# A change to a kernel

A Trainium2 kernel in raw Bass. Each change is traced through the code before it is run; then its result is given, and at the end why.

## The inputs

From the reference program:

~~~python
D_MODEL = 2048
BATCH = 1
SEQ = 256
DEPTH = 2
MIX_WIDTH = D_MODEL
HEAD_DIM = 128
ATTN_WIDTH = MIX_WIDTH // 2
N_HEADS = ATTN_WIDTH // HEAD_DIM
POOL_WIDTH = MIX_WIDTH - ATTN_WIDTH
POOL_WINDOWS = (2, 4, 8, 16)
N_POOL_GROUPS = len(POOL_WINDOWS)
POOL_GROUP = POOL_WIDTH // N_POOL_GROUPS
IN_WIDTH = 3 * ATTN_WIDTH + POOL_WIDTH
DILATED_CONFIGS = ((128, 1), (512, 4), (2048, 16))
Q_BLOCK = 64
ROPE_DIM = HEAD_DIM // 4
ROPE_THETA = 500000.0
D_FF = 4 * D_MODEL
EPS = 1e-6
NEG_BIG = -1e30
kernel_name = "hybrid_dilated_attn_multiscale_pool_encoder"
_drawn_inputs = setup_inputs
def setup_inputs(seed: int = 0) -> dict:
    key = jax.random.key(seed)
    ks = jax.random.split(key, 16)
    f32 = jnp.float32
    def gain(k, n):
        return 1.0 + 0.05 * jax.random.normal(k, (DEPTH, n), f32)
    x = jax.random.normal(ks[0], (BATCH, SEQ, D_MODEL), f32)
    positions = jnp.broadcast_to(jnp.arange(SEQ, dtype=jnp.int32), (BATCH, SEQ))
    return {
        "x": x,
        "positions": positions,
        "g_mix_pre": gain(ks[1], D_MODEL),
        "w_in": jax.random.normal(ks[2], (DEPTH, D_MODEL, IN_WIDTH), f32) * D_MODEL ** -0.5,
        "g_attn_out": gain(ks[3], ATTN_WIDTH),
        "w_pool": jax.random.normal(ks[4], (DEPTH, N_POOL_GROUPS, POOL_GROUP, POOL_GROUP), f32) * POOL_GROUP ** -0.5,
        "pool_scale": 1.0 + 0.1 * jax.random.normal(ks[5], (DEPTH, POOL_WIDTH), f32),
        "g_pool_out": gain(ks[6], POOL_WIDTH),
        "w_out": jax.random.normal(ks[7], (DEPTH, MIX_WIDTH, D_MODEL), f32) * MIX_WIDTH ** -0.5,
        "g_mix_post": gain(ks[8], D_MODEL),
        "g_ffn_pre": gain(ks[9], D_MODEL),
        "w_up": jax.random.normal(ks[10], (DEPTH, D_MODEL, D_FF), f32) * D_MODEL ** -0.5,
        "w_down": jax.random.normal(ks[11], (DEPTH, D_FF, D_MODEL), f32) * D_FF ** -0.5,
        "g_ffn_post": gain(ks[12], D_MODEL),
    }
def setup_inputs(seed=0):
    import zlib
    import numpy as np
    out = dict(_drawn_inputs(seed))
    spreads = {}
    factors = {}
    for name, (base, spread) in spreads.items():
        noise = np.random.default_rng([zlib.crc32(name.encode()), seed]).standard_normal(out[name].shape)
        drawn = base * np.exp(spread * noise) if base else spread * noise
        out[name] = __import__('jax').numpy.asarray(drawn.astype(out[name].dtype))
    for name, factor in factors.items():
        out[name] = (out[name] * factor).astype(out[name].dtype)
    return out
~~~

## The kernel

This version passes the check below. Parts that the changes do not touch are left out, as marked.

~~~python
import numpy as np
import concourse.bass as bass
from concourse import mybir
F32 = mybir.dt.float32
F32R = mybir.dt.float32r
I32 = mybir.dt.int32
ALU = mybir.AluOpType
ACT = mybir.ActivationFunctionType
AX = mybir.AxisListType
P = 128
D = 2048
SEQ = 256
DEPTH = 2
T = SEQ // P
HALF_W = D // 2
# ... lines 16 to 18 left out
D_FF = 4 * D
# ... lines 20 to 23 left out
CH = 512
KT = D // P
PAIRS = 4
FF_GROUPS = D_FF // D
UNITS_A = 8
CHUNKS = D // CH
HU_B1 = 2 * UNITS_A
HU_B2 = HU_B1 + CHUNKS
HU_F = HU_B2 + CHUNKS
HU_GROUP = 4 * CHUNKS
# ... lines 34 to 36 left out
ACC_F = ACC_B2 + CHUNKS
# ... lines 38 to 50 left out
COL_X1, COL_P, COL_A, COL_POST1, COL_X2, COL_POST2 = 0, 2, 4, 6, 8, 10
# ... lines 52 to 62 left out
RING = 2 * PAIRS
RAW = PAIRS
XG_SLOTS = 2
T_INIT = POST_LAYER // 2
SLOTS = 2 * RING
# ... lines 68 to 93 stand in the diff
    return l * (8 * FF_GROUPS - 2) + g * 8 + u * 2 + b - 2
def wide_done(l, g):
    return l * FF_GROUPS + g + 1
def trunc_bits(v, bits):
    m, e = np.frexp(v)
    return float(np.ldexp(np.trunc(np.ldexp(m, bits)), int(e) - bits))
def build(nc, x_in, positions, g_mix_pre, w_in, g_attn_out, w_pool, pool_scale, g_pool_out,
          w_out, g_mix_post, g_ffn_pre, w_up, w_down, g_ffn_post, out):
    top = [((nc.sbuf_base + 31) // 32) * 32]
    def region(nbytes):
        at = top[0]
        top[0] += (nbytes + 31) // 32 * 32
# ... lines 106 to 113 left out
    kept_sums = at("kept_sums", [P, T, SHARED, CH], F32, r_x)
    x_kept = nc.dram_tensor("x_kept", (DEPTH, T, P, D), F32, kind="Internal").ap()
    raw = own("raw", [P, RAW, 2 * CH])
# ... lines 117 to 140 left out
    acc = at("acc", [P, T, D], F32, r_acc)
# ... lines 142 to 188 left out
    rstd = own("rstd", [P, 12])
# ... lines 190 to 196 left out
    rt = [at(f"rt{n}", [P, T, ROPE // 2], F32, r_top + 4 * n * T * ROPE // 2) for n in range(6)]
    rt_i = at("rt_i", [P, T, ROPE // 2], I32, r_top + 4 * 6 * T * ROPE // 2)
    freq = at("freq", [P, ROPE // 2], F32, r_top + 4 * 7 * T * ROPE // 2)
    pos_f = at("pos_f", [P, T], F32, r_top + 4 * 7 * T * ROPE // 2 + 2 * ROPE)
# ... lines 201 to 209 stand in the diff
    ones_made, warm_done = sem("ones_made"), sem("warm_done")
    x_loaded = [sem(f"x_loaded{n}") for n in range(2 * CHUNKS)]
    raw_loaded = [sem(f"raw_loaded{p}") for p in range(RAW)]
    side_loaded = [sem(f"side_loaded{p}") for p in range(RAW)]
# ... lines 214 to 217 left out
    hi_made, lo_made, w_used = sem("hi_made"), sem("lo_made"), sem("w_used")
    acc_done = sem("acc_done")
    acc_free = [sem(f"acc_free{t}") for t in range(T)]
# ... lines 221 to 228 left out
    third_done = sem("third_done")
    s_step, s_hi_made, s_lo_made = sem("s_step"), sem("s_hi_made"), sem("s_lo_made")
    t_step, t_third = sem("t_step"), sem("t_third")
    t_hi_made, t_lo_made, t_used = sem("t_hi_made"), sem("t_lo_made"), sem("t_used")
    shared_free, q_step = sem("shared_free"), sem("q_step")
# ... lines 234 to 256 left out
    def c_cols(c):
        return slice(c * CH, (c + 1) * CH)
# ... lines 259 to 271 left out
    def result_stands(eng, t, result, hu):
        if t == 0:
            eng.wait_ge(acc_done, result + 1)
        else:
            eng.wait_ge(w_used, RING + PAIRS * hu + PAIRS)
    with nc.Block() as block:
        @block.sync
        def _(sp):
# ... lines 280 to 283 left out
            def load_half(w, l, row, col, hu, which=range(PAIRS), after=0):
                for p in which:
                    sp.wait_ge(lo_made, (hu - after) * PAIRS + p + 1)
                    src = w[ld(l, 1), ld(row + p * 2 * P, 2 * P), ld(col, CH)]
                    sp.dma_start(raw[:, p, :].rearrange("p (k c) -> p k c", k=2),
                                 src.rearrange("a (k p) c -> p (a k) c", p=P)
                                 ).then_inc(raw_loaded[p], 16)
            def load_side(l, row, col, p):
                src = w_down[ld(l, 1), ld(row + p * 2 * P, 2 * P), ld(col, CH)]
                sp.dma_start(raw_side[:, p, :].rearrange("p (k c) -> p k c", k=2),
# ... lines 294 to 298 left out
            def load_post_row(g, l):
                src = g[ld(l, 1), :].to_broadcast([P, D])
                sp.dma_start(post_row[:, :], src).then_inc(post_row_loaded, 16)
            def load_wide(l, g, q, hu):
                j = pair_at(g, q)
                for i in range(SLOTS):
                    p = i % PAIRS
                    sp.wait_ge(lo_made, (hu + i // PAIRS) * PAIRS + p + 1)
                    src = w_down[ld(l, 1), ld(g * D + K_ORDER[q][i] * P, P), ld(j * 2 * CH, 2 * CH)]
                    sp.dma_start(raw[:, p, :], src.rearrange("a p c -> p (a c)")
                                 ).then_inc(raw_loaded[p], 16)
            def load_group(l, g, last=False):
                hu = l * HU_LAYER + HU_F + g * HU_GROUP
                with sp.Fori(0, CHUNKS) as u:
                    load_unit(w_up, l, 0, g * D + u * CH, hu + u * 2)
                load_wide(l, g, 0, hu + 2 * CHUNKS)
                if not last:
                    load_wide(l, g, 1, hu + 2 * CHUNKS + PAIR_HALVES)
                    return
                low = g * D + HALF_W
                for p in range(PAIRS):
                    load_half(w_down, l, g * D, 2 * CH, hu + 12, (p,))
                    sp.wait_ge(w_used, RING + PAIRS * (hu + 2 * CHUNKS))
                    load_side(l, low, 2 * CH, p)
                load_half(w_down, l, g * D, 3 * CH, hu + 14, after=1)
                for p in range(PAIRS):
                    sp.wait_ge(lo_made, (hu + 14) * PAIRS + p + 1)
# ... lines 326 to 337 left out
            sp.wait_ge(raw_used, 1)
# ... lines 339 to 348 left out
            for l in range(DEPTH):
# ... lines 350 to 353 left out
                sp.wait_ge(acc_done, l * ACC_LAYER + 1)
                sp.wait_ge(post_ready, T_INIT + l * POST_LAYER)
                if l > 0:
                    sp.wait_ge(last_ready, l * LAST_LAYER)
# ... lines 358 to 363 left out
                sp.wait_ge(pooled_ready, l * 8 + 8)
# ... lines 365 to 373 left out
            for t in range(T):
                for c in range(CHUNKS):
                    sp.wait_ge(x_ready, 16 * DEPTH + t * CHUNKS + c + 1)
                    sp.dma_start(out_rows[t][:, c_cols(c)], x[:, t, c_cols(c)]).then_inc(stored, 16)
            sp.wait_ge(stored, 16 * T * CHUNKS)
        @block.tensor
        def _(pe):
            def pair(t, p, hu, half, hi, lo, k0, bank, first, last, result):
                slot = half * PAIRS + p
                begin, end = first and p == 0, last and p == PAIRS - 1
                if begin:
                    pe.wait_ge(acc_free[t], result + 1)
# ... lines 386 to 395 left out
                if t == 1:
                    mm.then_inc(w_used, 1)
                elif end:
                    mm.then_inc(acc_done, 1)
# ... lines 400 to 407 left out
            def turned_unit(hu, result, before=None):
                for n in range(4):
                    b, half = n % 2, n // 2
                    if half == 0:
                        pe.wait_ge(acc_free[b], result + 1)
                    for p in range(PAIRS):
# ... lines 414 to 429 left out
                        if b == 1:
                            mm.then_inc(w_used, 1)
                    if (b, half) == (0, 1):
                        mm.then_inc(acc_done, 1)
# ... lines 434 to 452 left out
            pe.sem_inc(w_used, RING)
            for n in range(2):
                pe.sem_inc(acc_free[n], 1)
# ... lines 456 to 488 left out
            for t in range(T):
                pe.wait_ge(acc_free[t], 1)
            pe.wait_ge(raw_loaded[0], 16)
# ... lines 492 to 498 left out
            pe.sem_inc(w_used, 1)
# ... lines 500 to 511 left out
            for l in range(DEPTH):
# ... lines 513 to 589 left out
                def mix_values(c):
                    if c == 0:
                        for t in range(T):
                            pe.wait_ge(acc_free[t], a0 + 8 + 1)
# ... lines 594 to 658 left out
                def turn_f(t):
                    pe.wait_ge(f_ready, l * 32 + t + 1)
                    for j in range(4):
                        tr = pe.transpose(t_bank[t][:, h_cols(j)], act_f[:, t, h_cols(j)],
                                          ident[:, :])
                    tr.then_inc(tb_done[t], 1)
                def three(bank, xh, xl, wh, wl, start, stop):
                    pe.matmul(bank, xh, in_turn(wh), start=start, stop=False)
                    pe.matmul(bank, xh, in_turn(wl), start=False, stop=False)
                    return pe.matmul(bank, xl, in_turn(wh), start=False, stop=stop)
                def bank_free(t, c, q, result):
                    pe.wait_ge(acc_free[t], result + (c if q else 1))
                def seven(g, q, n, hu, result):
                    i = SEVEN_AT[q][n]
# ... lines 673 to 679 stand in the diff
                    sh, sl = s_hi[n], s_lo[n]
# ... lines 681 to 687 stand in the diff
                    three(ssa_bank[:, :], sh[:, 2, :], sl[:, 2, :], w_hi[:, s0, right],
                          w_lo[:, s0, right], begin, end)
                    three(t_bank[0][:, :], f_hi[:, k0, early], f_lo[:, k0, early], w_hi[:, s0, left],
# ... lines 691 to 699 stand in the diff
                        bank_free(0, 0, q, result)
                    mm = three(acc_pair[0][:, 0, :], f_hi[:, k1, early], f_lo[:, k1, early],
                               w_hi[:, s1, left], w_lo[:, s1, left], first, closing)
                    if closing:
                        mm.then_inc(acc_done, 2)
                    if first:
                        bank_free(0, 1, q, result)
                    three(acc_pair[0][:, 1, :], sh[:, 3, :], sl[:, 3, :], w_hi[:, s1, right],
                          w_lo[:, s1, right], first, closing).then_inc(w_used, 1)
                    if first:
                        bank_free(1, 0, q, result)
# ... lines 711 to 717 stand in the diff
                        slot, kt = i % RING, K_ORDER[q][i]
                        if i in SEVEN_AT[q]:
                            seven(g, q, SEVEN_AT[q].index(i), hu, result)
                        if i - i % 2 in SEVEN_AT[q]:
                            continue
# ... lines 723 to 725 left out
                        for t in range(T):
                            for c in range(2):
                                begin = i == 2 and (t, c) == (1, 1)
# ... lines 729 to 734 left out
                                if (t, c) == (1, 1):
                                    mm.then_inc(w_used, 1)
                                elif i == SLOTS - 1 and t == 0:
                                    mm.then_inc(acc_done, 1)
                                elif i == SLOTS - 1:
                                    mm.then_inc(third_done, 1)
                def group(g, first, last):
# ... lines 742 to 756 left out
                    def down_last(n, p):
                        if (n, p) in ((2, 3), (3, 2), (3, 3)) and l < DEPTH - 1:
                            pe.wait_ge(shared_free, shared_done(l, FF_GROUPS - 1))
# ... lines 760 to 769 left out
        def _(act):
            def split_hi(hu, half, which=range(PAIRS)):
                for p in which:
                    act.wait_ge(raw_loaded[p], hu * 16 + 16)
                    act.wait_ge(w_used, hu * PAIRS + p + 1)
                    act.copy(w_hi[:, half * PAIRS + p, :], raw[:, p, :]).then_inc(hi_made, 1)
            def side_hi(n, hu, which=range(PAIRS)):
                for p in which:
                    act.wait_ge(side_loaded[p], 16 * n + 16)
                    act.sem_inc(raw_loaded[p], 16)
                    act.wait_ge(w_used, hu * PAIRS + p + 1)
                    act.copy(w_hi[:, PAIRS + p, :], raw_side[:, p, :]).then_inc(hi_made, 1)
# ... lines 782 to 787 left out
            def stationary_hi(i, dst, slot, k):
                act.wait_ge(xg_ready, i + 1)
                act.copy(dst, xg[:, slot, :].rearrange("p (k n) -> p k n", k=k)).then_inc(st_hi, 1)
# ... lines 791 to 807 left out
            def activate(l, t):
                result_stands(act, t, l * ACC_LAYER + ACC_F, l * HU_LAYER + HU_F + 1)
                act.activation(halves(act_f[:, t, :]), put_back(acc_bank[t]), ACT.Relu
                               ).then_inc(acc_free[t], 1)
                act.wait_ge(acc_free[t], 1 + l * ACC_LAYER + ACC_F + 1)
# ... lines 813 to 824 left out
            def take_proj(l, u, t):
                act.wait_ge(rstd_ready, T + l * RS_LAYER + RS_X1 + t + 1)
                result_stands(act, t, l * ACC_LAYER + u, l * HU_LAYER + u * 2 + 1)
                act.mul(halves(proj_out(u, t)), put_back(acc_bank[t]), rstd[:, COL_X1 + t:COL_X1 + t + 1]
                        ).then_inc(acc_free[t], 1)
# ... lines 830 to 833 left out
            def h_first(t):
                act.wait_ge(h_f_ready, t + 1)
                act.copy(h_hi[:, 0:4, h_cols(t)], h_f[:, t, :, :]).then_inc(h_hi_made, 2)
# ... lines 837 to 842 left out
            act.copy(warm[:, :], ones[:, :]).then_inc(warm_done, 1)
# ... lines 844 to 867 left out
            for l in range(DEPTH):
# ... lines 869 to 883 left out
                act.copy(rstd_row[:, :], o_bank[:, 0:SEQ]).then_inc(row_ready, 1)
# ... lines 885 to 931 left out
                def take_qk(c):
                    for e in range(2):
                        act.wait_ge(tb_done[e], l * TB_LAYER + TB_QK + 2 * c + 1)
                        act.copy(qk_hi[:, e, :], t_bank[e][:, :]).then_inc(qk_hi_made, 1)
# ... lines 936 to 956 left out
                def take_mix(t, c):
                    act.wait_ge(rstd_ready, T + l * RS_LAYER + RS_P + 1)
                    result_stands(act, t, a0 + ACC_B1 + c, hu0 + HU_B1 + c)
                    act.mul(halves(acc[:, t, c_cols(c)]), put_back(acc_bank[t]),
                            rstd[:, COL_P + t:COL_P + t + 1]).then_inc(acc_free[t], 1)
                for c in range(CHUNKS):
# ... lines 963 to 967 left out
                    act.activation(o_sq[:, :], o_bank[:, :], ACT.Square).then_inc(o_squared, 1)
# ... lines 969 to 980 left out
                def post_square(base, n, result, t, c):
                    act.wait_ge(acc_free[t], 1 + result + 1)
# ... lines 983 to 1008 left out
                def take_half(g, u, b):
# ... lines 1010 to 1015 left out
                    act.copy(act_f[:, b, :].rearrange("p (k a n) -> p k a n", k=2, a=2),
                             acc_pair[b][:, :, SEQ:].rearrange("p k (n a) -> p k a n", a=2)
                             ).then_inc(half_taken, 1)
                def turned_hi(g, u, b):
                    act.wait_ge(acc_free[b], 1 + a0 + ACC_F + g * 8 + u + 1)
                    act.activation(act_f[:, b, :], act_f[:, b, :], ACT.Relu).then_inc(relu_made, 1)
                    act.wait_ge(relu_made, turned_no(l, g, u, b) + 1)
                    act.activation(act_f[:, b, :], act_f[:, b, :], ACT.Square).then_inc(f_ready, 1)
                    act.wait_ge(f_ready, l * 32 + g * 8 + u * 2 + b + 1)
                    act.copy(f_part(f_hi, u, b),
# ... lines 1026 to 1032 stand in the diff
                    if i in SEVEN_AT[q]:
                        act.wait_ge(t_third, seven_no(l, g, q, SEVEN_AT[q].index(i)) + 1)
                    split_hi(hu, i // PAIRS % 2, (i % PAIRS, i % PAIRS + 1))
                def wide_hi(g, q, begin, end=SLOTS):
                    for i in range(begin, end, 2):
                        two_hi(g, q, i)
                        if i in SEVEN_AT[q]:
                            sums_hi(g, q, SEVEN_AT[q].index(i))
# ... lines 1041 to 1049 stand in the diff
                    hu = hu0 + HU_F + 2 * CHUNKS + PAIR_HALVES * q
                    act.wait_ge(rstd_ready, T + l * RS_LAYER + RS_X2 + T)
                    for t in range(T):
                        for c in range(2):
                            if q == 0 and t == 0:
                                act.wait_ge(acc_done, result + c + 1)
                            elif q == 0 and c == 0:
                                act.wait_ge(third_done, wide_done(l, 0))
                            elif q == 0 or (t, c) == (0, 1):
                                act.wait_ge(w_used, RING + PAIRS * (hu + PAIR_HALVES))
# ... lines 1060 to 1066 stand in the diff
                def sums_hi(g, q, n):
# ... lines 1068 to 1074 stand in the diff
                    if u == 2:
                        split_hi(hu + 2, 0, (0, 1))
                        s_rest(g, 1)
                        split_hi(hu + 2, 0, (2, 3))
# ... lines 1079 to 1085 left out
                    if (u, 0) in SEVEN_UNIT:
                        s_rest(g, SEVEN_UNIT.index((u, 0)))
                    split_hi(hu + 3, 1, (3,))
                    turned_hi(g, u, 1)
                def last_unit(g):
                    u = CHUNKS - 1
                    two_hi(g, 0, 0)
                    sums_hi(g, 0, 0)
                    two_hi(g, 0, 2)
                    s_rest(g, 3)
                    take_half(g, u, 0)
# ... lines 1097 to 1107 stand in the diff
                        h_first_unit(l, 1, hu)
                        split_hi(hu + 2, 0)
                        f_chunk_hi(0)
# ... lines 1111 to 1128 left out
                    else:
                        for u in range(CHUNKS):
                            if last and u == CHUNKS - 1:
                                act.wait_ge(q_step, 16 * l + 8)
                                act.dma_start(x[:, 0, :], x_kept[l, 0]).then_inc(x_back[0], 16)
# ... lines 1134 to 1140 stand in the diff
                            first_shared(g)
                        two_hi(g, 1, 2)
                        if first:
                            first_sums(0)
                        wide_hi(g, 1, 4)
                        split_hi(hu + 16, 0, (0, 1))
                        if first:
                            first_sums(1)
                        split_hi(hu + 16, 0, (2, 3))
# ... lines 1150 to 1156 stand in the diff
                        act.dma_start(bias[:, :, :], bias_kept).then_inc(tables_back, 16)
                        act.dma_start(over_count[:, :, :], over_kept).then_inc(tables_back, 16)
                    side_hi(2 * l, hu + 13)
                    split_hi(hu + HU_GROUP - 2, 0)
                    side_hi(2 * l + 1, hu + HU_GROUP - 1)
# ... lines 1162 to 1172 left out
                    if l < DEPTH - 1:
# ... lines 1174 to 1177 left out
                        act.wait_ge(lo_made, (hu + HU_GROUP) * PAIRS + RAW)
# ... lines 1179 to 1187 left out
        def _(dve):
# ... lines 1189 to 1205 left out
            def add_posts(l, h, which):
                for i in which:
# ... lines 1208 to 1222 left out
                    dve.scalar_tensor_tensor(x[:, t, c_cols(c)], part,
                                             rstd[:, col:col + 1], x[:, t, c_cols(c)],
                                             ALU.mult, ALU.add).then_inc(x_ready, 1)
            def last_gain(l, h, t, result):
                c = CHUNKS - 1
                dve.wait_ge(post_row_loaded, l * 32 + 16 * (2 - h))
                dve.wait_ge(acc_free[t], 1 + result + 1)
                dve.tensor_tensor(xg[:, POST_SLOT[h, t, c], :], acc[:, t, c_cols(c)],
                                  post_row[:, c_cols(c)], ALU.mult).then_inc(last_ready, 1)
# ... lines 1232 to 1278 left out
            dve.memset(rstd[:, :], 1.0).then_inc(setup_done, 1)
# ... lines 1280 to 1282 left out
            dve.tensor_copy(gain[:, G_MIX:G_MIX + KT], s_bank[0][:, 0:KT]).then_inc(gain_ready, 1)
# ... lines 1284 to 1338 left out
            def other_gains():
# ... lines 1340 to 1352 left out
                dve.tensor_tensor(gains_half[:, 1, 0:DEPTH, :], half_rows(1),
                                  gains_half[:, 2, 0:DEPTH, :], ALU.mult).then_inc(gains_ready, 1)
# ... lines 1355 to 1359 left out
            for l in range(DEPTH):
# ... lines 1361 to 1382 left out
                def turned_u(pos, b):
                    g = 2 * (pos - 1) + b
                    result_stands(dve, b, a0 + pos, hu0 + 2 * pos + 1)
                    dve.tensor_reduce(u_t[:, 2 * g:2 * g + 2, EDGE:EDGE + SEQ].rearrange(
# ... lines 1387 to 1389 left out
                                      AX.X, ALU.add).then_inc(acc_free[b], 1)
                def pool_rows(g):
                    u = u_t[:, 2 * g:2 * g + 2, :]
                    inner = u[:, :, EDGE:EDGE + SEQ]
                    dve.wait_ge(acc_free[g % 2], 1 + a0 + 1 + g // 2 + 1)
# ... lines 1395 to 1447 left out
                for t in range(T):
                    dve.wait_ge(acc_free[t], 1 + a0 + 6)
# ... lines 1450 to 1456 left out
                    for n, (a, b) in enumerate(((x1, cs), (x2, sn), (x2, cs), (x1, sn))):
                        dve.tensor_tensor(rope_tmp[:, n], a, b, ALU.mult).then_inc(rope_step, 1)
# ... lines 1459 to 1486 left out
                dve.tensor_scalar(mean_sq[:, COL_P:COL_P + 2], ssa_bank[:, T:2 * T],
                                  1.0 / HALF_W, EPS, ALU.mult, ALU.add).then_inc(mean_ready, 1)
# ... lines 1489 to 1494 left out
                def masked_scores(c):
                    for e in range(2):
# ... lines 1497 to 1500 left out
                        dve.scalar_tensor_tensor(
                            probs[:, e].rearrange("p t n -> p (t n)"), s_bank[e][:, :],
                            float(P) ** -0.5, bias[:, :, :].rearrange("p t n -> p (t n)"),
                            ALU.mult, ALU.add).then_inc(score_ready, 1)
# ... lines 1505 to 1507 left out
                def normalised(c):
                    for e in range(2):
# ... lines 1510 to 1515 left out
                        dve.tensor_scalar(probs[:, e, 1, :], probs[:, e, 1, :], rden[:, h, 1:2],
                                          None, ALU.mult).then_inc(prob_ready, 1)
# ... lines 1518 to 1542 left out
                def mixed(t, c):
                    result_stands(dve, t, a0 + ACC_B2 + c, hu0 + HU_B2 + c)
                    dst = halves(acc[:, t, c_cols(c)])
                    dve.scalar_tensor_tensor(dst, put_back((acc_bank, s_bank)[c % 2][t]),
                                             rstd[:, COL_A + t:COL_A + t + 1],
                                             dst, ALU.mult, ALU.add
                                             ).then_inc(acc_free[t], 1)
# ... lines 1550 to 1553 left out
                dve.tensor_scalar(mean_sq[:, COL_A:COL_A + 2], ssa_bank[:, 0:2],
                                  1.0 / HALF_W, EPS, ALU.mult, ALU.add).then_inc(mean_ready, 1)
# ... lines 1556 to 1583 left out
                def turned_sum(g, u, b):
                    dve.wait_ge(half_taken, turned_no(l, g, u, b) + 1)
                    z = act_f[:, b, :].rearrange("p (k a n) -> p k a n", k=2, a=2)
                    dve.tensor_tensor(z, acc_pair[b][:, :, 0:SEQ].rearrange("p k (n a) -> p k a n", a=2),
                                      z, ALU.add).then_inc(acc_free[b], 1)
# ... lines 1589 to 1596 left out
                def down_sum(g, c, t, bank):
                    dst = halves(acc[:, t, ld(c * CH, CH)])
                    dve.scalar_tensor_tensor(dst, put_back(bank),
                                             rstd[:, COL_X2 + t:COL_X2 + t + 1], dst,
                                             ALU.mult, ALU.add).then_inc(acc_free[t], 1)
                def narrow_sum(g, c, t):
                    result_stands(dve, t, a0 + ACC_F + g * 8 + CHUNKS + c,
                                  hu0 + HU_F + g * HU_GROUP + 2 * CHUNKS + c * 2 + 1)
                    down_sum(g, c, t, acc_bank[t])
                def wide_sums(g, q):
                    result = a0 + ACC_F + g * 8 + CHUNKS + 2 * q
# ... lines 1608 to 1627 stand in the diff
                                      ).then_inc(s_step, 1)
                    dve.tensor_tensor(out[:, 2, :], z[:, 0, h_cols(0)], z[:, 0, h_cols(1)],
                                      ALU.subtract).then_inc(s_step, 1)
                    dve.wait_ge(s_step, no + 2)
                    dve.tensor_tensor(out[:, 1, :], out[:, 0, :], z[:, 0, h_cols(0)], ALU.subtract
                                      ).then_inc(s_step, 1)
                    dve.wait_ge(s_step, no + 3)
# ... lines 1635 to 1673 stand in the diff
                    dve.tensor_tensor(low[:, :, :], t_sum[t_buffer(q, n)][:, :, :],
                                      high[:, :, :].bitcast(F32), ALU.subtract
                                      ).then_inc(t_lo_made, 1)
# ... lines 1677 to 1695 stand in the diff
                    def into(t, c, part):
                        dst = halves(acc[:, t, c_cols(2 * j + c)])
                        dve.scalar_tensor_tensor(dst, put_back(part),
                                                 rstd[:, COL_X2 + t:COL_X2 + t + 1], dst,
                                                 ALU.mult, ALU.add).then_inc(q_step, 1)
                    if which == 0:
                        done = FF_GROUPS * 8 - (8 if j else 2)
                        for t in range(T):
                            dve.wait_ge(acc_free[t], 1 + a0 + ACC_F + done)
                        dve.wait_ge(shared_free, shared_done(l, FF_GROUPS - 1 - j))
                        dve.tensor_tensor(q6, q6, q1, ALU.add).then_inc(q_step, 1)
                        into(0, 0, q1)
                    elif which == 1:
                        dve.wait_ge(q_step, base + 1)
                        dve.tensor_tensor(q7, q7, q6, ALU.add).then_inc(q_step, 1)
                        dve.tensor_tensor(q6, q6, q5, ALU.add).then_inc(q_step, 1)
                    elif which == 2:
                        dve.wait_ge(q_step, base + 4)
                        into(1, 0, q7)
                        dve.tensor_tensor(q5, q5, q7, ALU.add).then_inc(q_step, 1)
                    else:
                        into(0, 1, q6)
                        dve.wait_ge(q_step, base + 6)
                        into(1, 1, q5)
# ... lines 1720 to 1730 stand in the diff
                        if not first:
                            wide_sums(g, q)
                    elif q == 0:
                        split_lo(nxt, 0, (0, 1))
# ... lines 1735 to 1745 left out
                def group(g, first, last):
                    hu = hu0 + HU_F + g * HU_GROUP
                    def turned_unit(u):
# ... lines 1749 to 1756 left out
                        if (u, 0) in SEVEN_UNIT:
                            s_sums(g, SEVEN_UNIT.index((u, 0)))
# ... lines 1759 to 1762 left out
                        if (u, 0) in SEVEN_UNIT:
                            s_rest(g, SEVEN_UNIT.index((u, 0)))
                        split_lo(hu + u * 2 + 3, 1, (3,))
                        f_stands(g, u, 1)
                        if (u, 1) in SEVEN_UNIT:
                            s_sums(g, SEVEN_UNIT.index((u, 1)))
# ... lines 1769 to 1791 stand in the diff
                        split_lo(hu + 2, 0)
                        f_chunk_lo(0)
                        split_lo(hu + 3, 1)
# ... lines 1795 to 1849 left out
        def _(pool):
            def stationary_lo(i, hi, lo, slot, k):
                pool.wait_ge(st_hi, i + 1)
                pool.tensor_tensor(lo, xg[:, slot, :].rearrange("p (k n) -> p k n", k=k),
                                   hi.bitcast(F32), ALU.subtract).then_inc(st_lo, 1)
# ... lines 1855 to 1868 left out
            def side_gain(h, t, c, result):
                pool.wait_ge(acc_free[t], 1 + result + 1)
                pool.tensor_tensor(xg[:, POST_SLOT[h, t, c], :], acc[:, t, c_cols(c)],
                                   post_row[:, c_cols(c)], ALU.mult).then_inc(post_ready, 1)
# ... lines 1873 to 2012 left out
~~~

## The check

Each version is built for the chip and then run in the instruction-level simulator with its race detector on. The run must end, and the outputs must be finite and agree with the reference within bounds. A version can fail by a data race, a semaphore race, a deadlock, NaN or inf, wrong values, a read of memory that it has not written, or a refusal by the build. The simulator fills memory that was never written with NaN and refuses most reads of bytes that still belong to an earlier tile.

## Change 1, to the kernel above

~~~diff
--- before.py
+++ after.py
@@ -68,26 +68,24 @@
 PAIR_HALVES = SLOTS // PAIRS
 WIDE_LAYER = 2 * FF_GROUPS - 1
 SEVEN_AT = ((0, 4, 6, 10, 12), (0, 4, 8, 12, 14))
-COUPLES = len(SEVEN_AT[0])
-SEVEN_UNIT = ((1, 0), (1, 1), (2, 0), (2, 1), (3, 0))
-PLAIN_K = (0, 1, 2, 3, 14, 15)
+COUPLES = tuple(len(at) for at in SEVEN_AT)
+LAYER_COUPLES = FF_GROUPS * COUPLES[0] + (FF_GROUPS - 1) * COUPLES[1]
+SEVEN_UNIT = ((1, 0), (1, 1), (2, 0), (2, 1), (3, 0))[:max(COUPLES)]
 SHARED = 4
 def k_order(q):
-    plain, order = iter(PLAIN_K), []
+    pairs = [4 * u + 2 * b for u, b in SEVEN_UNIT[:COUPLES[q]]]
+    plain, order = iter([k for k in range(0, KT, 2) if k not in pairs]), []
     for i in range(0, SLOTS, 2):
-        if i in SEVEN_AT[q]:
-            u, b = SEVEN_UNIT[SEVEN_AT[q].index(i)]
-            order += [4 * u + 2 * b, 4 * u + 2 * b + 1]
-        else:
-            order += [next(plain), next(plain)]
+        k = pairs[SEVEN_AT[q].index(i)] if i in SEVEN_AT[q] else next(plain)
+        order += [k, k + 1]
     return order
 K_ORDER = (k_order(0), k_order(1))
 def t_buffer(q, n):
-    return (q * COUPLES + n) % 2
+    return (q * COUPLES[0] + n) % 2
 def pair_at(g, q):
     return (q + g + 1) % 2
 def seven_no(l, g, q, n):
-    return ((l * WIDE_LAYER) + g * 2 + q) * COUPLES + n
+    return l * LAYER_COUPLES + g * sum(COUPLES) + q * COUPLES[0] + n
 def shared_done(l, g):
     return SHARED * (l * FF_GROUPS + g + 1)
 def turned_no(l, g, u, b):
@@ -201,9 +199,8 @@
     acc_pair = [nc.alloc_psum_tensor(f"acc_pair{t}", [P, 2, CH], F32) for t in range(T)]
     acc_bank = [pair[:, 0, :] for pair in acc_pair]
     s_bank = [pair[:, 1, :] for pair in acc_pair]
-    t_bank = [nc.alloc_psum_tensor(f"t_bank{n}", [P, CH], F32) for n in range(2)]
-    o_bank = nc.alloc_psum_tensor("o_bank", [P, CH], F32)
-    ssa_bank = nc.alloc_psum_tensor("ssa_bank", [P, CH], F32)
+    shared = nc.alloc_psum_tensor("shared", [P, SHARED, CH], F32)
+    ssa_bank, t_bank, o_bank = shared[:, 0, :], [shared[:, 1, :], shared[:, 2, :]], shared[:, 3, :]
     sem = nc.alloc_semaphore
     gains_loaded, others_loaded, pos_loaded = (sem("gains_loaded"), sem("others_loaded"),
                                                sem("pos_loaded"))
@@ -673,7 +670,7 @@
                     no, s0, s1 = seven_no(l, g, q, n), i % RING, i % RING + 1
                     k0, k1 = K_ORDER[q][i], K_ORDER[q][i + 1]
                     first = n == 0
-                    begin, end = first and (q == 1 or g == 0), n == COUPLES - 1 and q == 0
+                    begin, end = first and (q == 1 or g == 0), n == COUPLES[0] - 1 and q == 0
                     closing = i == SLOTS - 2
                     left, right = c_cols(0), c_cols(1)
                     early, late = h_cols(0), h_cols(1)
@@ -681,7 +678,7 @@
                     th, tl = t_hi[t_buffer(q, n)], t_lo[t_buffer(q, n)]
                     if q == 0:
                         pe.wait_ge(flo_made, l * 32 + g * 8 + k1 // 2 + 1)
-                        pe.wait_ge(s_lo_made, (l * FF_GROUPS + g) * COUPLES + n + 1)
+                        pe.wait_ge(s_lo_made, (l * FF_GROUPS + g) * len(SEVEN_UNIT) + n + 1)
                     if first and q == 1:
                         pe.wait_ge(shared_free, shared_done(l, g))
                     pe.wait_ge(lo_made, (hu + i // PAIRS) * PAIRS + i % PAIRS + 2 + RAW)
@@ -691,9 +688,9 @@
                           w_lo[:, s0, left], begin, end).then_inc(w_used, 1)
                     def shared_products():
                         pe.wait_ge(t_lo_made, no + 1)
-                        three(t_bank[1][:, :], sh[:, 0, :], sl[:, 0, :], th[:, 0, :], tl[:, 0, :],
+                        three(o_bank[:, :], sh[:, 1, :], sl[:, 1, :], th[:, 0, :], tl[:, 0, :],
                               begin, end).then_inc(t_used, 1)
-                        three(o_bank[:, :], sh[:, 1, :], sl[:, 1, :], th[:, 1, :], tl[:, 1, :],
+                        three(t_bank[1][:, :], sh[:, 0, :], sl[:, 0, :], th[:, 2, :], tl[:, 2, :],
                               begin, end).then_inc(t_used, 1)
                     if first:
                         shared_products()
@@ -711,7 +708,7 @@
                     else:
                         shared_products()
                     three(acc_pair[1][:, 0, :], f_hi[:, k1, late], f_lo[:, k1, late],
-                          th[:, 2, :], tl[:, 2, :], first, closing).then_inc(t_used, 1)
+                          th[:, 1, :], tl[:, 1, :], first, closing).then_inc(t_used, 1)
                 def down_wide(g, q, hu, result):
                     last_plain = max(i for i in range(SLOTS) if i - i % 2 not in SEVEN_AT[q])
                     for i in range(SLOTS):
@@ -1026,7 +1023,7 @@
                              act_f[:, b, :].rearrange("p (k n) -> p k n", k=2)
                              ).then_inc(fhi_made, 1)
                 def s_rest(g, n):
-                    act.wait_ge(s_step, 4 * ((l * FF_GROUPS + g) * COUPLES + n) + 4)
+                    act.wait_ge(s_step, 4 * ((l * FF_GROUPS + g) * len(SEVEN_UNIT) + n) + 4)
                     act.copy(s_hi[n][:, :, :], s_sum[n][:, :, :]).then_inc(s_hi_made, 1)
                 def two_hi(g, q, i):
                     hu = hu0 + HU_F + g * HU_GROUP + 2 * CHUNKS + PAIR_HALVES * q + i // PAIRS
@@ -1041,9 +1038,9 @@
                 def first_shared(g):
                     if g == 0:
                         act.wait_ge(x_saved, 16 * T * (l + 1))
-                    act.wait_ge(t_used, 3 * seven_no(l, g, 0, COUPLES) - 1)
-                    for k, bank in enumerate((ssa_bank, t_bank[0], t_bank[1], o_bank)):
-                        act.copy(kept_sums[:, 1 - pair_at(g, 0), k, :], bank[:, :]
+                    act.wait_ge(t_used, 3 * seven_no(l, g, 0, COUPLES[0]) - 1)
+                    for k in range(SHARED):
+                        act.copy(kept_sums[:, 1 - pair_at(g, 0), k, :], shared[:, k, :]
                                  ).then_inc(shared_free, 1)
                 def first_sums(q):
                     result = a0 + ACC_F + CHUNKS + 2 * q
@@ -1060,7 +1057,7 @@
                             elif t == 0:
                                 act.wait_ge(acc_done, result + 2)
                             elif c == 0:
-                                act.wait_ge(t_used, 3 * seven_no(l, 0, q, COUPLES))
+                                act.wait_ge(t_used, 3 * seven_no(l, 0, q, COUPLES[q]))
                             dst = halves(acc[:, t, c_cols(2 * pair_at(0, q) + c)])
                             act.mul(dst, put_back(acc_pair[t][:, c, :]),
                                     rstd[:, COL_X2 + t:COL_X2 + t + 1]).then_inc(acc_free[t], 1)
@@ -1068,7 +1065,7 @@
                     no = seven_no(l, g, q, n)
                     if (q, n) == (0, 1):
                         act.wait_ge(flo_made, l * 32 + g * 8 + 8)
-                    act.wait_ge(t_step, 3 * no + 3)
+                    act.wait_ge(t_step, 2 * no + 2)
                     act.copy(t_hi[t_buffer(q, n)][:, :, :], t_sum[t_buffer(q, n)][:, :, :]
                              ).then_inc(t_hi_made, 1)
                 def turned_unit(g, u, hu):
@@ -1097,11 +1094,15 @@
                     turned_hi(g, u, 0)
                     two_hi(g, 0, 4)
                     take_half(g, u, 1)
+                    two_hi(g, 0, 6)
                     turned_hi(g, u, 1)
-                    s_rest(g, 4)
+                    if len(SEVEN_UNIT) > 4:
+                        s_rest(g, 4)
                     if g == 0:
                         act.wait_ge(sq_done, l * SQ_LAYER + SQ_H2 + 8)
                     sums_hi(g, 0, 1)
+                    if 6 in SEVEN_AT[0]:
+                        sums_hi(g, 0, 2)
                 def group(g, first, last):
                     hu = hu0 + HU_F + g * HU_GROUP
                     if first:
@@ -1134,7 +1135,7 @@
                             if u < CHUNKS - 1:
                                 turned_unit(g, u, hu + u * 2)
                     last_unit(g)
-                    wide_hi(g, 0, 6)
+                    wide_hi(g, 0, 8)
                     if not last:
                         wide_hi(g, 1, 0, 2)
                         if g < T:
@@ -1150,7 +1151,7 @@
                         split_hi(hu + 17, 1)
                         return
                     split_hi(hu + 12, 0)
-                    act.wait_ge(t_used, 3 * seven_no(l, g, 0, COUPLES))
+                    act.wait_ge(t_used, 3 * seven_no(l, g, 0, COUPLES[0]))
                     act.dma_start(post_row[:, :], g_ffn_post[ld(l, 1), :].to_broadcast([P, D])
                                   ).then_inc(post_row_loaded, 16)
                     if l < DEPTH - 1:
@@ -1608,20 +1609,19 @@
                     hu = hu0 + HU_F + g * HU_GROUP + 2 * CHUNKS + PAIR_HALVES * q
                     for t in range(T):
                         dve.wait_ge(acc_free[t], 1 + a0 + ACC_F + 2 * CHUNKS)
-                        for c in range(2):
-                            if q == 0 and t == 0:
-                                dve.wait_ge(acc_done, result + c + 1)
-                            elif q == 0 and c == 0:
-                                dve.wait_ge(third_done, wide_done(l, g))
-                            elif q == 0 or (t, c) == (0, 1):
-                                dve.wait_ge(w_used, RING + PAIRS * (hu + PAIR_HALVES))
-                            elif t == 0:
-                                dve.wait_ge(acc_done, result + 2)
-                            elif c == 0:
-                                dve.wait_ge(t_used, 3 * seven_no(l, g, q, COUPLES))
-                            down_sum(g, 2 * pair_at(g, q) + c, t, acc_pair[t][:, c, :])
+                        if q == 0 and t == 0:
+                            dve.wait_ge(acc_done, result + 2)
+                        elif q == 0 or t == 0:
+                            dve.wait_ge(w_used, RING + PAIRS * (hu + PAIR_HALVES))
+                        else:
+                            dve.wait_ge(t_used, 3 * seven_no(l, g, q, COUPLES[q]))
+                        dst = acc[:, t, 2 * CH * pair_at(g, q):2 * CH * (pair_at(g, q) + 1)]
+                        dst = dst.rearrange("p (c a n) -> p c a n", c=2, a=2)
+                        banks = acc_pair[t][:, :, :].rearrange("p c (n a) -> p c a n", a=2)
+                        dve.scalar_tensor_tensor(dst, banks, rstd[:, COL_X2 + t:COL_X2 + t + 1], dst,
+                                                 ALU.mult, ALU.add).then_inc(acc_free[t], 2)
                 def s_sums(g, n):
-                    no = 4 * ((l * FF_GROUPS + g) * COUPLES + n)
+                    no = 4 * ((l * FF_GROUPS + g) * len(SEVEN_UNIT) + n)
                     z = act_f[:, SEVEN_UNIT[n][1], :].rearrange("p (k n) -> p k n", k=2)
                     out = s_sum[n]
                     dve.tensor_tensor(out[:, 0, :], z[:, 0, h_cols(1)], z[:, 1, h_cols(1)], ALU.add
@@ -1635,39 +1635,36 @@
                     dve.tensor_tensor(out[:, 3, :], z[:, 1, h_cols(0)], out[:, 1, :], ALU.subtract
                                       ).then_inc(s_step, 1)
                 def s_rest(g, n):
-                    dve.wait_ge(s_hi_made, (l * FF_GROUPS + g) * COUPLES + n + 1)
+                    dve.wait_ge(s_hi_made, (l * FF_GROUPS + g) * len(SEVEN_UNIT) + n + 1)
                     dve.tensor_tensor(s_lo[n][:, :, :], s_sum[n][:, :, :],
                                       s_hi[n][:, :, :].bitcast(F32), ALU.subtract
                                       ).then_inc(s_lo_made, 1)
+                def weight_third(g, q, n):
+                    i = SEVEN_AT[q][n]
+                    hu = hu0 + HU_F + g * HU_GROUP + 2 * CHUNKS + PAIR_HALVES * q + i // PAIRS
+                    top_r, low_r = (raw[:, i % PAIRS + m, c_cols(1)] for m in range(2))
+                    for m in range(2):
+                        dve.wait_ge(raw_loaded[i % PAIRS + m], hu * 16 + 16)
+                    dve.tensor_tensor(top_r, low_r, top_r, ALU.subtract).then_inc(t_third, 1)
                 def weight_sums(g, q, n):
                     no, i = seven_no(l, g, q, n), SEVEN_AT[q][n]
-                    hu = hu0 + HU_F + g * HU_GROUP + 2 * CHUNKS + PAIR_HALVES * q + i // PAIRS
-                    top, low = i % PAIRS, i % PAIRS + 1
-                    top_l, top_r = raw[:, top, c_cols(0)], raw[:, top, c_cols(1)]
-                    low_l, low_r = raw[:, low, c_cols(0)], raw[:, low, c_cols(1)]
+                    top = raw[:, i % PAIRS, :]
+                    low = raw[:, i % PAIRS + 1, :].rearrange("p (c n) -> p c n", c=2)
                     out = t_sum[t_buffer(q, n)]
-                    again = l + g + q > 0 or n > 1
-                    if (g, q, n) == (0, 0, 0) and l > 0:
-                        dve.wait_ge(t_used, 3 * no)
-                    elif again:
+                    if q * COUPLES[0] + n > 1:
                         dve.wait_ge(t_used, 3 * no - 5)
+                    elif l + g > 0:
+                        dve.wait_ge(t_used, 3 * seven_no(l, g, 0, 0))
                     elif n == 1:
                         dve.wait_ge(tables_saved, 32)
-                    dve.wait_ge(raw_loaded[top], hu * 16 + 16)
-                    dve.tensor_tensor(out[:, 0, :], top_r, top_l, ALU.subtract
+                    dve.wait_ge(t_third, no + 1)
+                    dve.tensor_tensor(out[:, 0, :], top[:, c_cols(1)], top[:, c_cols(0)], ALU.add
                                       ).then_inc(t_step, 1)
-                    dve.wait_ge(raw_loaded[low], hu * 16 + 16)
-                    dve.tensor_tensor(top_r, low_r, top_r, ALU.subtract).then_inc(t_third, 1)
-                    dve.wait_ge(t_step, 3 * no + 1)
-                    if again:
-                        dve.wait_ge(t_used, 3 * no - 4)
-                    dve.tensor_tensor(out[:, 1, :], low_r, out[:, 0, :], ALU.subtract
-                                      ).then_inc(t_step, 1)
-                    dve.wait_ge(t_step, 3 * no + 2)
-                    if again:
+                    dve.wait_ge(t_step, 2 * no + 1)
+                    if q * COUPLES[0] + n > 1:
                         dve.wait_ge(t_used, 3 * no - 3)
-                    dve.tensor_tensor(out[:, 2, :], low_l, out[:, 1, :], ALU.subtract
-                                      ).then_inc(t_step, 1)
+                    dve.tensor_tensor(out[:, 1:3, :], low, out[:, 0:1, :].to_broadcast([P, 2, CH]),
+                                      ALU.subtract).then_inc(t_step, 1)
                 def sums_lo(g, q, n):
                     low, high = t_lo[t_buffer(q, n)], t_hi[t_buffer(q, n)]
                     dve.wait_ge(t_hi_made, seven_no(l, g, q, n) + 1)
@@ -1677,19 +1674,27 @@
                 def two_lo(g, q, i):
                     hu = hu0 + HU_F + g * HU_GROUP + 2 * CHUNKS + PAIR_HALVES * q + i // PAIRS
                     split_lo(hu, i // PAIRS % 2, (i % PAIRS, i % PAIRS + 1))
+                def couple_lo(g, q, i):
+                    n = SEVEN_AT[q].index(i)
+                    weight_sums(g, q, n)
+                    two_lo(g, q, i)
+                    if i + 2 in SEVEN_AT[q]:
+                        weight_third(g, q, n + 1)
+                    sums_lo(g, q, n)
                 def wide_lo(g, q, begin):
                     for i in range(begin, SLOTS, 2):
-                        if i in SEVEN_AT[q]:
-                            weight_sums(g, q, SEVEN_AT[q].index(i))
-                        two_lo(g, q, i)
-                        if i in SEVEN_AT[q]:
-                            sums_lo(g, q, SEVEN_AT[q].index(i))
+                        if i not in SEVEN_AT[q]:
+                            two_lo(g, q, i)
+                            continue
+                        if i - 2 not in SEVEN_AT[q]:
+                            weight_third(g, q, SEVEN_AT[q].index(i))
+                        couple_lo(g, q, i)
                 def shared_sums(g):
-                    dve.wait_ge(t_used, 3 * seven_no(l, g, 0, COUPLES) - 1)
+                    dve.wait_ge(t_used, 3 * seven_no(l, g, 0, COUPLES[0]) - 1)
                     dve.wait_ge(shared_free, shared_done(l, g - T))
-                    for k, bank in enumerate((ssa_bank, t_bank[0], t_bank[1], o_bank)):
-                        dst = kept_sums[:, 1 - pair_at(g, 0), k, :]
-                        dve.tensor_tensor(dst, bank[:, :], dst, ALU.add).then_inc(shared_free, 1)
+                    dst = kept_sums[:, 1 - pair_at(g, 0), :, :]
+                    dve.tensor_tensor(dst, shared[:, :, :], dst, ALU.add
+                                      ).then_inc(shared_free, SHARED)
                 def combine(j, which):
                     q7, q1, q5, q6 = (kept_sums[:, 1 - j, k, :] for k in range(SHARED))
                     base = 16 * l + 8 * (1 - j)
@@ -1720,11 +1725,14 @@
                         dve.wait_ge(q_step, base + 8)
                 def wide_pair(g, q, first, last=False):
                     nxt = hu0 + HU_F + g * HU_GROUP + 2 * CHUNKS + PAIR_HALVES * (q + 1)
-                    wide_lo(g, q, (6, 4)[q])
+                    if q == 0 and 6 in SEVEN_AT[0]:
+                        weight_sums(g, 0, 2)
+                        two_lo(g, 0, 8)
+                        sums_lo(g, 0, 2)
+                    wide_lo(g, q, (10 if 6 in SEVEN_AT[0] else 8, 4)[q])
                     if q == 0 and not last:
-                        weight_sums(g, 1, 0)
-                        two_lo(g, 1, 0)
-                        sums_lo(g, 1, 0)
+                        weight_third(g, 1, 0)
+                        couple_lo(g, 1, 0)
                         if g >= T:
                             shared_sums(g)
                         two_lo(g, 1, 2)
@@ -1769,23 +1777,28 @@
                         turned_lo(g, u, 1)
                     def last_unit():
                         u = CHUNKS - 1
-                        weight_sums(g, 0, 0)
-                        two_lo(g, 0, 0)
-                        sums_lo(g, 0, 0)
+                        weight_third(g, 0, 0)
+                        couple_lo(g, 0, 0)
                         two_lo(g, 0, 2)
                         s_rest(g, 3)
                         if first:
                             mean_x(l, 1, u - 2)
                         turned_sum(g, u, 0)
+                        weight_third(g, 0, 1)
                         weight_sums(g, 0, 1)
                         f_stands(g, u, 0)
-                        s_sums(g, 4)
+                        if len(SEVEN_UNIT) > 4:
+                            s_sums(g, 4)
                         turned_lo(g, u, 0)
                         two_lo(g, 0, 4)
                         turned_sum(g, u, 1)
+                        if 6 in SEVEN_AT[0]:
+                            weight_third(g, 0, 2)
+                        two_lo(g, 0, 6)
                         f_stands(g, u, 1)
                         turned_lo(g, u, 1)
-                        s_rest(g, 4)
+                        if len(SEVEN_UNIT) > 4:
+                            s_rest(g, 4)
                         sums_lo(g, 0, 1)
                     if first:
                         h_first_unit(l, 1, hu)
~~~

### Trace

1. Hunks in order.
- Constants: `COUPLES` becomes a tuple, `LAYER_COUPLES` is new, and `k_order`, `t_buffer` and `seven_no` are rewritten.
- PSUM: `t_bank`, `o_bank` and `ssa_bank` become slices of one tensor `shared` [P, 4, 512].
- `seven`: new `begin`/`end` and `s_lo_made` counts; operands `th[0]`, `th[1]`, `th[2]` change places.
- ACT: `s_rest` count; `first_shared` and `first_sums` counts; `sums_hi` waits for `2 * no + 2`.
- ACT `last_unit`: gains `two_hi(g, 0, 6)` and `sums_hi(g, 0, 2)`; `wide_hi` starts at 8.
- DVE `wide_sums`: one instruction over two banks, `acc_free` +2.
- DVE: `weight_third` split out of `weight_sums`; new `couple_lo`; `wide_lo` rewritten; `shared_sums` is one instruction.
- DVE `wide_pair` and `last_unit`: reordered around `raw` slots 2 and 3.

2. Do the index tables keep their values? `SEVEN_UNIT` gives pairs 4, 6, 8, 10, 12, so the plain k are 0, 2, 14, as in `PLAIN_K`. `LAYER_COUPLES` is 4*5 + 3*5 = 35, equal to `WIDE_LAYER` 7 times 5. With g = 1, q = 1, n = 2, both formulas give 17 for l = 0. `t_buffer` is unchanged. Closed.

3. PSUM: `acc_pair` takes four banks and `shared` four (4 * 2 KiB per partition), eight in all. Each 512-wide fp32 slice is one bank, so every matmul still targets a single bank. `t_bank[n][:, ...]` and `ssa_bank[:, 0:2]` only need slicing; `s_bank` is already an AP of that kind.

4. Is the algebra kept? Write B11 = `top_l`, B12 = `top_r`, B21 = `low_l`, B22 = `low_r`. `weight_third` makes `top_r` = B22 - B12. Then `out[0]` = B22 - B12 + B11, which was the old `out[1]`. `out[1]` = B21 minus that, the old `out[2]`, and `out[2]` = B22 minus that = B12 - B11, the old `out[0]`. On PE, `o_bank` takes `sh[1]` with `th[0]`, `t_bank[1]` takes `sh[0]` with `th[2]`, and `acc_pair[1][:, 0]` takes `th[1]`. Each product is the former one, in the former bank.

5. Buffer reuse in `t_sum`, `t_hi` and `t_lo`. For q*5 + n > 1, `out[0]` waits for `3 * no - 5`, the first increment of couple no - 2, which is the product using `th[0]`. `out[1:3]` waits for `3 * no - 3`, all three increments. For n = 0, 1 of q = 0, with l + g > 0, the wait is `3 * seven_no(l, g, 0, 0)`, every couple before this group. At l = 1, g = 0 that is 105, which also covers the buffer-0 couple of the short last group. `t_step` is now +2 per couple and both printed waits use 2*no. Those counts agree.

6. `wide_sums`: for q = 0, t = 0, `acc_done` at `result + 2` covers both banks; t = 1 waits for the last `w_used`, raised at (1, 1). For q = 1, t = 0, `w_used` at i = 15 comes from the bank 1 matmul, after bank 0. The Trainium skill's TensorE page says matmuls complete in program order, so the later increment covers the earlier bank. The two-bank read is legal for VectorE, with PSUM as only one tensor input. `acc_free` +2 only skips an intermediate value.

7. Can `last_unit` deadlock? ACT runs `take_half(g, u, 1)`, then `two_hi(g, 0, 6)`, which needs `t_third` for n = 2. DVE issues `weight_third(g, 0, 2)` after `turned_sum(g, u, 1)`, which needs that same `take_half`. The loads for i = 6, 7 need `lo_made` of i = 2, 3, from `two_lo(g, 0, 2)` earlier. `w_used` for i = 6 needs the item eight earlier, used in the unit whose result `take_half` already awaited. No cycle appears here.

8. Who reads `raw` slots 2 and 3 for couple n = 2, i = 6? `SEVEN_AT[0]` contains 6, so DVE in `last_unit` runs `weight_third(g, 0, 2)`, which rewrites the right half of `raw[:, 2]`, then `two_lo(g, 0, 6)`. After that come `f_stands`, `turned_lo`, `s_rest` and `sums_lo(g, 0, 1)`. Only later, in `wide_pair`, does `weight_sums(g, 0, 2)` run. It reads `top = raw[:, i % PAIRS, :]` = `raw[:, 2]` and `raw[:, i % PAIRS + 1, :]` = `raw[:, 3]`. In the old order, `weight_sums` came before `two_lo` for this couple.

9. Does anything keep slot 2 until then? `load_wide` waits for `sp.wait_ge(lo_made, (hu + i // PAIRS) * PAIRS + p + 1)` before refilling. Let H be the wide pair's first half. For i = 10, p = 2, the threshold is 4*(H + 2) + 3 = 4H + 11. PE's wait for second item i + 1 of a couple is 4H + i + 2 + `RAW`, hence item j is done at 4H + j + 1 + 4. Item 6 is thus 4H + 11, exactly the refill threshold. `two_lo(g, 0, 6)` raises `lo_made` to 4H + 11 and 4H + 12, and the loads of i = 10 and i = 11 into slots 2 and 3 may start. Loads i = 8, 9 stand before them on the queue and need only items 4 and 5, done by `two_lo(g, 0, 4)`.

10. Could the body of `split_lo`, which is left out, hold back the increment? The loads of i = 10 must have landed before `two_lo(g, 0, 10)`, and their threshold is item 6, so the release belongs to `two_lo(g, 0, 6)`. Does `weight_sums` exclude the refill by another wait? Its waits are `t_used` at `3 * no - 5`, `t_third` at `no + 1` and `t_step`. At l = 0, g = 0, no = 2, these are `t_used` 1, `t_third` 3, `t_step` 5, then `t_used` 3. `t_used` comes from PE's couple 0, `t_third` from before the release, and none comes from the load. The load has no semaphore from `weight_sums` either. The DMA write and the VectorE reads of slots 2 and 3 are unordered. If the refill lands first, the sums also mix k rows of items 10 and 11 into couple 2.

11. Other couples. i = 0 and q = 1 pass through `couple_lo`, where `weight_sums` precedes `two_lo`. i = 4 has `weight_sums(g, 0, 1)` before `two_lo(g, 0, 4)`. In `wide_lo` from 10, `weight_third` of i = 12 is issued after `two_lo` of 10 and touches slots 0 and 1, whose sums precede their own release. `t_third` stays in couple order. Only i = 6 is exposed.

12. Weighing: index tables, algebra, buffer counts and bank merging hold. The fault is met first in layer 0, group 0, with no ordering path on any schedule: `raw` slots 2 and 3 are released by `two_lo(g, 0, 6)` while `weight_sums(g, 0, 2)` still has to read them. Wrong values would follow, but the race detector should speak before any comparison. The forecast is a data race between the refill DMA from the sync queue and the VectorE sums.

Verdict before the run: it fails with a data race (chance of passing: 5 in 100).

### Result

The version was refused by the build.

~~~text
AssertionError: scalar_tensor_tensor: in0 lowers to [[1024, 128], [512, 2], [1, 2], [2, 256]], which has 3 free dimensions of more than one element; the compiler back end takes at most two besides the partition dimension (contiguous dimensions merge: slice or rearrange the operand so that they do, or issue one scalar_tensor_tensor per outer index) (the compiler back end: "ScalarTensorTensor instruction requires 2D or 3D inputs")
  line 1860, in _: group(g, g == 0, g == FF_GROUPS - 1)
  line 1818, in group: wide_pair(g, 0, first, last)
  line 1740, in wide_pair: wide_sums(g, q)
  line 1621, in wide_sums: dve.scalar_tensor_tensor(dst, banks, rstd[:, COL_X2 + t:COL_X2 + t + 1], dst,
~~~

## Trying a fix

The build refuses `scalar_tensor_tensor` in `wide_sums`: `in0` is `banks`, lowered to [512, 2], [1, 2], [2, 256] behind the partition dimension. The change's view `p c (n a) -> p c a n` keeps bank, parity and column apart; none merge, so three free dimensions meet a limit of two. Step 6 judged only the counts and PSUM access. One `down_sum` per bank leaves [1, 2], [2, 256], the deleted call's form, keeps the merged waits and raises `acc_free` by two in all. No other printed line shows this slip. The refusal came before the race of steps 8 to 10 could show: `two_lo(g, 0, 6)` releases `raw` slots 2 and 3 before `weight_sums(g, 0, 2)` reads them. The release must follow the sums; moving `two_lo` adds no earlier wait on PE.

~~~diff
--- before.py
+++ after.py
@@ -1616,9 +1616,6 @@
                         else:
                             dve.wait_ge(t_used, 3 * seven_no(l, g, q, COUPLES[q]))
-                        dst = acc[:, t, 2 * CH * pair_at(g, q):2 * CH * (pair_at(g, q) + 1)]
-                        dst = dst.rearrange("p (c a n) -> p c a n", c=2, a=2)
-                        banks = acc_pair[t][:, :, :].rearrange("p c (n a) -> p c a n", a=2)
-                        dve.scalar_tensor_tensor(dst, banks, rstd[:, COL_X2 + t:COL_X2 + t + 1], dst,
-                                                 ALU.mult, ALU.add).then_inc(acc_free[t], 2)
+                        for c in range(2):
+                            down_sum(g, 2 * pair_at(g, q) + c, t, acc_pair[t][:, c, :])
                 def s_sums(g, n):
                     no = 4 * ((l * FF_GROUPS + g) * len(SEVEN_UNIT) + n)
@@ -1728,4 +1725,5 @@
                     if q == 0 and 6 in SEVEN_AT[0]:
                         weight_sums(g, 0, 2)
+                        two_lo(g, 0, 6)
                         two_lo(g, 0, 8)
                         sums_lo(g, 0, 2)
@@ -1795,5 +1793,6 @@
                         if 6 in SEVEN_AT[0]:
                             weight_third(g, 0, 2)
-                        two_lo(g, 0, 6)
+                        else:
+                            two_lo(g, 0, 6)
                         f_stands(g, u, 1)
                         turned_lo(g, u, 1)
~~~

Each bank now lowers to two free dimensions, and the `acc_free` totals stand. The refill of slots 2 and 3 waits for `lo_made` raised after `weight_sums(g, 0, 2)`. The later `two_lo` could stall a waiter, but PE's couples 0 and 1 need only items up to 5, and ACT's `sums_hi(g, 0, 2)` waits for sums that stay in place. A left-out wait or the unbuilt `shared_sums` could still fail; a pass is likelier. Chance of passing: 77 in 100.

The patched version passed the check.

The run confirms that the refusal is gone and that no second fault stops the check; the patched version was not run on a chip. The patch cures both faults, though no run showed the race or tested either hunk alone. "[1, 2], [2, 256]" rests on the left-out `put_back`, and the release by `two_lo` rests on the left-out body of `split_lo`. Given up are the two-bank instruction and the early `two_lo(g, 0, 6)`; running `weight_sums(g, 0, 2)` before it in `last_unit` was another place, which was not tried.

## Why change 1 failed

The deciding rule comes from the message: for `scalar_tensor_tensor` it bounds the free dimensions of more than one element that an operand keeps once contiguous ones have merged. Before the change, slicing one c at a time protected these lines.

The second fault, which no run showed, has its own rule: a DMA that refills a buffer must be ordered after the buffer's last read, and among the printed waits `lo_made` alone could order it here. Formerly `weight_sums` stood before `two_lo` for every couple.

On a chip. The build refuses this version, so no program exists and nothing reaches a chip.

The trace in hindsight. Step 6 went wrong. It closed `wide_sums` with "The two-bank read is legal for VectorE, with PSUM as only one tensor input", having checked memory and bank count but never the operand's shape, which the printed `rearrange` gives.

Steps 8 to 10 describe a real hazard, and their count of 4H + 11 holds. The patched version agrees with it: `two_lo(g, 0, 6)` now follows `weight_sums(g, 0, 2)`, so the refill's own threshold covers the sums. Step 12 repeated the false finding of step 6 when it said that "bank merging" holds, and it ranked the race first, although a build refusal precedes any simulation.

To carry over. When a tensor operand of `scalar_tensor_tensor` takes a new shape, as when per-bank calls are merged into one, write out its [step, count] list, merge the contiguous dimensions and count the free ones of more than one element: at most two are accepted. Settle this before weighing any race, since the build is checked first.
